# A change to a kernel

A Trainium2 kernel in raw Bass. Each change is traced through the code before it is run; then its result is given, and at the end why.

## The inputs

From the reference program:

~~~python
D_MODEL = 1024
BATCH = 1
SEQ = 1024
DEPTH = 1
D_MIX = D_MODEL
D_A = D_MIX // 2
D_B = D_MIX - D_A
HEAD_DIM = 64
N_GROUPS_A = D_A // HEAD_DIM
N_GROUPS_B = D_B // HEAD_DIM
K_SHORT = 3
K_CONFORMER = 31
K_FFN = 3
D_FF = 2816
D_IN = 3 * D_A + 2 * D_B
RMS_EPS = 1e-6
LN_EPS = 1e-5
DEPTH_2 = 2
N_A = DEPTH_2 // 2
N_B = DEPTH_2 - N_A
EXPAND = 2
A_WIDTH = EXPAND * D_MODEL
POOL_WINDOWS = (2, 4, 8, 16)
N_POOL_GROUPS = len(POOL_WINDOWS)
GROUP_WIDTH = A_WIDTH // N_POOL_GROUPS
N_HEADS = D_MODEL // HEAD_DIM
N_KV_HEADS = max(1, N_HEADS // 8)
GQA_GROUPS = N_HEADS // N_KV_HEADS
B_WIDTH = N_HEADS * HEAD_DIM
WINDOW = 128
BLOCK = 128
N_BUCKETS = 32
MAX_DISTANCE = 128
EPS = 1e-6
NEG_INF = -1e30
_drawn_inputs = setup_inputs
def setup_inputs(seed=0):
    out = dict(first_inputs(seed))
    for name, value in second_inputs(seed + 1).items():
        if name != "x":
            out[name + "_2"] = value
    return out
def setup_inputs(seed=0):
    import zlib
    import numpy as np
    out = dict(_drawn_inputs(seed))
    spreads = {}
    factors = {'conv_b_b': 4.085,
     'ln_b_b': 7.492,
     'norm_g_2': 4.152,
     'ada_b_2': 3.799,
     'a_scale_2': 3.038,
     'kv_norm_g_2': 8.0,
     'kv_ada_b_2': 8.0,
     'b_sinks_2': 64.0,
     'rel_bias_2': 3.25}
    for name, (base, spread) in spreads.items():
        noise = np.random.default_rng([zlib.crc32(name.encode()), seed]).standard_normal(out[name].shape)
        drawn = base * np.exp(spread * noise) if base else spread * noise
        out[name] = __import__('jax').numpy.asarray(drawn.astype(out[name].dtype))
    for name, factor in factors.items():
        out[name] = (out[name] * factor).astype(out[name].dtype)
    return out
~~~

## The kernel

This version passes the check below. Parts that the changes do not touch are left out, as marked.

~~~python
import math
from contextlib import ExitStack
import concourse.bass as bass
from concourse import mybir
P = 128
D = 1024
S = 1024
HALF = S // 2
KT = D // P
DM = 512
MT = DM // P
DFF = 2816
FT = DFF // P
TAPS = 31
POOL_WINDOWS = (2, 4, 8, 16)
GROUPS = len(POOL_WINDOWS)
HEADS, HD = 16, 64
BLOCK = 128
# ... lines 19 to 29 left out
NVEC = _at
# ... lines 31 to 33 left out
PAIR_PLACES = ([n % 3 for n in range(14)]
               + [2] + [0, 1, 2] * 10 + [0, 1]
               + [0, 1, 2, 0, 1, 2, 1] * GROUPS)
SLAB_PLACE = [2 * p + h for p in PAIR_PLACES for h in (0, 1)]
# ... lines 38 to 41 left out
FFN_SLAB, POOL_SLAB, ATT_SLAB = 28, 94, 150
# ... lines 43 to 50 left out
Z_TILE = Q_TILE + 16
def slab_ends():
    ends, t = [], 0
    def products(slabs, crossed=True):
# ... lines 55 to 100 left out
def build(nc, x_in, vec_in, slab_in, ada_in, c_in, rel_in, sink_in, row_scratch, skew_scratch, out):
# ... lines 102 to 104 left out
    with root:
        def sb(scope, name, shape, dt=f32):
            return scope.enter_context(nc.sbuf_tensor(name, shape, dt))
        def sem(name):
            return root.enter_context(nc.semaphore(name))
        X = sb(root, "stream", [P, KT, S])
        HH = sb(root, "norm_hi", [P, KT, S], f32r)
        HL = sb(root, "norm_lo", [P, KT, S], f32r)
        WH = [sb(root, f"w_hi{n}", [P, 1024], f32r) for n in range(6)]
        WL = [sb(root, f"w_lo{n}", [P, 1024], f32r) for n in range(6)]
        RAW = [sb(root, f"w_raw{n}", [P, 1024]) for n in range(2)]
        vec = sb(root, "vec", [P, NVEC])
        ones = sb(root, "ones", [P, P])
# ... lines 118 to 122 left out
        zero = sb(root, "zero", [P, 1])
# ... lines 124 to 131 left out
        stat_col = sb(root, "stat_column", [P, 2, 4])
        gain_sq = sb(root, "fin1_gain_squared", [P, KT])
        with ExitStack() as s:
            MYH = [sb(s, f"mix_y_hi{n}", [P, 2, S], f32r) for n in range(2)]
            MYL = [sb(s, f"mix_y_lo{n}", [P, 2, S], f32r) for n in range(2)]
            UB = [sb(s, f"glu{n}", [P, 1056]) for n in range(5)]
# ... lines 138 to 145 left out
        with ExitStack() as s:
# ... lines 147 to 151 left out
            T = [sb(s, f"temp{n}", [P, 1044]) for n in range(3)]
# ... lines 153 to 156 left out
                BIAS = sb(s2, "bias", [P, 8, 2 * BLOCK])
# ... lines 158 to 165 left out
        bank = [psum[:, n, :] for n in range(8)]
        ACC = psum[:, 6:8, :].rearrange("p a b -> p (a b)")
        vec_ready = sem("vec_ready")
        x_ready = [sem(f"x_ready{n}") for n in range(8)]
        rel_ready, sink_ready = sem("rel_ready"), sem("sink_ready")
        setup_done = sem("setup_done")
        distance_done, rows_out, skew_out = (sem(n) for n in ("distance_done", "rows_out", "skew_out"))
        bias_ready = [sem(f"bias_ready{n}") for n in range(4)]
        raw_ready = [sem(f"raw_ready{n}") for n in range(2)]
        keys_ready = sem("keys_ready")
        w_hi_done, slab_ready = sem("w_hi_done"), sem("slab_ready")
# ... lines 177 to 192 stand in the diff
                             "ln_scaled", "ln_silu"))
        f_conv, f_silu, f_mul, f_hi, f_lo = (sem(n) for n in ("f_conv", "f_silu", "f_mul", "f_hi", "f_lo"))
        c_loaded, c_ready, ada_loaded, ada_summed, ada_read = (
            sem(n) for n in ("c_loaded", "c_ready", "ada_loaded", "ada_summed", "ada_read"))
        gains_done = sem("gains_done")
        p_done, p_hi, p_lo, gy_hi, gy_lo = (sem(n) for n in ("p_done", "p_hi", "p_lo", "gy_hi", "gy_lo"))
        v_turned, v_hi, v_split, ident_zero, ident_done = (
            sem(n) for n in ("v_turned", "v_hi", "v_split", "ident_zero", "ident_done"))
        scored, biased, gap_done, exp_done, inv_done, normed, turned, turned_hi, turned_split, mixed, o_read = (
            sem(n) for n in ("scored", "biased", "gap_done", "exp_done", "inv_done", "normed", "turned",
                             "turned_hi", "turned_split", "mixed", "o_read"))
        az_done, ay_hi, ay_lo, out_done = sem("az_done"), sem("ay_hi"), sem("ay_lo"), sem("out_done")
        def hs(half):
# ... lines 206 to 223 stand in the diff
            return 1 if (u % 16) // 2 == 0 else 0
        def chunks(u, chunk=0):
            return sum(2 - first_chunk(w) for w in range(u)) + max(0, chunk - first_chunk(u))
# ... lines 227 to 239 stand in the diff
            if n == FFN:
                return v("ffn_g", k)
            if n == FIN1:
                return v("fin1_g", k)
            if n == FIN2:
                return v("fin2_g", k)
            at = KT * {POOL: 0, KV: 1, ATT: 2}[n] + k
            return gains[:, at:at + 1]
        def shift(n, k):
            if n not in (POOL, KV, ATT):
                return None
            at = {POOL: SHIFT0, KV: SHIFTKV, ATT: SHIFT1}[n] + k
            return mods[:, at:at + 1]
# ... lines 253 to 266 stand in the diff
                        sp.wait_ge(slab_ready, 2 * i + n - 1)
                        sp.dma_start(RAW[n][:, :], slab_in[2 * i + n + ahead, :, :]).then_inc(raw_ready[n], 16)
            load_slabs(2, LAST_GATE)
            load_slabs(LAST_GATE, LAST_GATE + 2, 2)
            load_slabs(LAST_GATE + 2, LAST_GATE + 4, -2)
            load_slabs(LAST_GATE + 4, ATT_SLAB)
            sp.wait_ge(slab_ready, ATT_SLAB - 1)
# ... lines 274 to 293 left out
        def _(gp):
# ... lines 295 to 306 left out
            def lows(first, last):
                for g in range(first, last):
                    lower(g, g, SLAB_PLACE[g])
# ... lines 310 to 312 left out
            def sums(n, free=None, first=0, last=16):
                if free:
                    gp.wait_ge(*free)
                base = SUMS_BEFORE[n]
                for m in range(first, last):
                    half, k = divmod(m, 8)
                    dst = sum_place(n, half)
                    if k == 0:
                        continue
                    gp.wait_ge(square_done, 16 * base + m + 1)
                    if k > 1:
                        gp.wait_ge(sum_done, 14 * base + 7 * half + k - 1)
                    nc.gpsimd.tensor_tensor(dst, squares(n, m - 1) if k == 1 else dst, squares(n, m), ALU.add
                                            ).then_inc(sum_done, 1)
            nc.gpsimd.memset(ident[:, :], 1.0).then_inc(ident_zero, 1)
# ... lines 328 to 347 stand in the diff
                            part = body(T[2], half)
                            if n > 1:
# ... lines 350 to 356 stand in the diff
                                            MYH[j // 2][:, j % 2, hs(half)].bitcast(f32), ALU.subtract).then_inc(my_lo, 1)
            for half in range(2):
                dst = body(T[2], half)
                for j in range(1, MT):
# ... lines 361 to 368 stand in the diff
                for n in range(FFN_SLAB + 6, FFN_SLAB + 12):
                    lower(n + 6 * i, n, SLAB_PLACE[n])
            lows(POOL_SLAB, POOL_SLAB + 2)
            sums(FIN1, (f_lo, FT + 1))
            lows(POOL_SLAB + 2, POOL_SLAB + 6)
            with gp.Fori(0, GROUPS - 1) as i:
# ... lines 375 to 393 left out
            for m in range(POOL_FROM, 16):
                gp.wait_ge(stream_gained, m - POOL_FROM + 1)
                gp.wait_ge(rstd_copied, 1)
                part = X[:, m - 8, hs(1)]
                nc.gpsimd.tensor_tensor(part, part, body(T[2], 1), ALU.mult).then_inc(pool_normed, 1)
        @block.tensor
        def _(pe):
            def products(dst, terms):
                for n, (wh, wl, xh, xl) in enumerate(terms):
                    nc.tensor.matmul(dst, wh, xh, start=n == 0, stop=False)
                    nc.tensor.matmul(dst, wh, xl, start=False, stop=False)
# ... lines 405 to 416 stand in the diff
                    pe.wait_ge(square_done, 16 * SUMS_BEFORE[FIN2] + 16)
                    terms = [(sum_place(n, half), ones), (squares(n, 15), ones)]
                elif n == POOL:
                    pe.wait_ge(gained_sum, 8 * half + 8)
                    terms = [(body(T[2], half), ones)]
                else:
                    pe.wait_ge(sum_done, sums)
                    terms = [(sum_place(n, half), ones)]
                columns(stat_bank(n, half), terms).then_inc(stat_done, 1)
            def columns(dst, terms):
                for b in range(4):
                    for n, (summed, weight) in enumerate(terms):
                        last = nc.tensor.matmul(dst[:, b:b + 1], summed[:, P * b:P * b + P], weight[:, 0:1],
                                                start=n == 0, stop=n == len(terms) - 1)
                return last
            def across(dst, half):
                for b in range(4):
                    last = nc.tensor.matmul(dst[:, P * b:P * b + P], stat_col[:, half, b:b + 1].to_broadcast([P, P]),
                                            ident[:, :], start=True, stop=True)
                return last
            def spread(n, half):
                pe.wait_ge(rstd_done, 2 * STATS_BEFORE[n] + half + 1)
                across(stat_bank(n, half), half).then_inc(spread_done, 1)
            def slab_tile(t, place, half, at=None):
                terms = []
                for k in range(KT):
                    cols = slice(P * k, P * k + P)
# ... lines 444 to 450 left out
                        pe.wait_ge(reader, count - 3 + j)
            def gated_pair(t, g, norm, before=()):
                pe.wait_ge(slab_ready, g + 2)
                place = SLAB_PLACE[g]
                for half in range(2):
# ... lines 456 to 464 stand in the diff
                                spread(norm, 1)
                        pe.wait_ge(lo_done, APPLIED_BEFORE[norm] + 8 * half + k + 1)
                        cols = slice(P * k, P * k + P)
                        xh, xl = HH[:, k, hs(half)], HL[:, k, hs(half)]
                        for n in range(2):
                            dst, wh, wl = bank[(t + 2 * half + n) % 4], WH[place + n][:, cols], WL[place + n][:, cols]
                            nc.tensor.matmul(dst, wh, xh, start=k == 0, stop=False)
                            nc.tensor.matmul(dst, wh, xl, start=False, stop=False)
                            last = nc.tensor.matmul(dst, wl, xh, start=False, stop=k == KT - 1)
                            if k == KT - 1:
                                last.then_inc(tiles, 1)
            def pair_job(t, g, place, own_base, before, crossed=True, part=range(4)):
                order = [(0, 0), (1, 0), (0, 1), (1, 1)] if crossed else [(0, 0), (0, 1), (1, 0), (1, 1)]
                for j in part:
                    n, half = order[j]
                    if j == 0:
                        pe.wait_ge(slab_ready, g + 1)
                    if n == 1 and order[j - 1][0] == 0 and j < 3:
                        pe.wait_ge(slab_ready, g + 2)
                    freed(j, act_read, own_base, before)
                    slab_tile(t + j, place + n, half)
            def down_job(t, g, place, own_base, before, yh, yl, norm=None, between=None):
                pe.wait_ge(slab_ready, g + 2)
                for j in range(16):
# ... lines 489 to 491 left out
                    if norm is not None and j == 11:
                        stat(norm, 0)
                    if norm is not None and j == 12:
                        spread(norm, 0)
                    freed(j, dve_read, own_base, before)
                    cols = slice(P * e, P * e + P)
                    products(bank[(t + j) % 4], [(WH[place + r][:, cols], WL[place + r][:, cols],
# ... lines 499 to 526 stand in the diff
                    pe.wait_ge(my_lo, 4 * n + (4 if n < 2 else 2 + 2 * (m // 8)))
            for n in range(4):
                down_job(OUT_TILE + 16 * n, 20 + 2 * n, SLAB_PLACE[20 + 2 * n], 16 * n,
                         [(dve_read, 16 * n)] if n else [(act_read, 40)], MYH[n % 2], MYL[n % 2],
                         norm=FFN if n == 3 else None, between=lambda m, n=n: out_between(n, m))
            gated_pair(FFN_TILE, FFN_SLAB, FFN, [(dve_read, 64)])
# ... lines 533 to 543 left out
            with pe.Fori(0, FFN_LOOPS - 1) as i:
# ... lines 545 to 548 left out
                for j in range(16):
                    half, e = divmod(j, 8)
                    freed(j, dve_read, d, [(act_read, a + 8)])
                    cols = slice(P * e, P * e + P)
# ... lines 553 to 564 left out
            down_job(t + 20, g + 4, SLAB_PLACE[g + 4], 224, [(dve_read, 224)], FYH[:, 1:3, :], FYL[:, 1:3, :],
                     norm=POOL, between=last_y)
# ... lines 567 to 715 left out
            for j in range(32):
# ... lines 717 to 725 left out
                place, cols = SLAB_PLACE[g + 2 * n], slice(P * e, P * e + P)
# ... lines 727 to 734 left out
        def _(act):
            loads = [0]
            def weight_hi(g, at, place, refill):
                if refill is not None:
                    act.wait_ge(tiles, refill)
                act.wait_ge(raw_ready[at % 2], 8 * (g - at % 2) + 16)
                nc.scalar.copy(WH[place][:, :], RAW[at % 2][:, :]).then_inc(w_hi_done, 1)
            def weight_his(first, last):
                for g in range(first, last):
# ... lines 744 to 756 stand in the diff
                elif half == 1:
                    act.wait_ge(sum_done, at + k - 1)
                if n == FIN1 and m >= 2:
                    act.wait_ge(gained_sum, m - 1)
                nc.scalar.activation(squares(n, m), X[:, k, hs(half)], ACT.Square).then_inc(square_done, 1)
            def load_roots():
                act.wait_ge(setup_done, 1)
                nc.scalar.activation(scrap[:, :], eps[:, 0:1], ACT.Sqrt).then_inc(table_loaded, 1)
                loads[0] += 1
                act.wait_ge(table_loaded, loads[0])
# ... lines 767 to 777 stand in the diff
                if shift(n, k) is None:
                    nc.scalar.copy(HH[:, k, hs(half)], piece(n, m)).then_inc(hi_done, 1)
                else:
                    nc.scalar.activation(HH[:, k, hs(half)], piece(n, m), ACT.Identity, bias=shift(n, k)
                                         ).then_inc(hi_done, 1)
# ... lines 783 to 795 left out
                for m in range(7, 16):
                    hi(n, m)
                    if between:
                        between(m)
            def read_tile(t, dst, func=ACT.Copy, scale=1.0):
# ... lines 801 to 836 stand in the diff
                    if j:
                        act.wait_ge(my_lo, 2 * j)
                    read_tile(t + half, body(T[0], half))
                for half in range(2):
                    if j:
# ... lines 842 to 863 stand in the diff
                                     scale=1.0 / DM).then_inc(ln_root, 1)
            for m, (half, j) in enumerate(LN_ORDER):
                if m % 2 == 0:
                    act.wait_ge(tiles, OUT_TILE + (16, 16, 24, 32)[m // 2])
                if m in (4, 6):
                    weight_his(22 + m, 24 + m)
# ... lines 870 to 1023 left out
            for u in range(32 + 4):
                if u < 4:
                    read_tile(Q_TILE + 12 + u, Q[:, 6 + u // 2, hs(u % 2)], scale=HD ** -0.5)
                if u >= 4:
# ... lines 1028 to 1032 left out
                    for side in range(2):
                        rows = slice(HD * side, HD * side + HD)
                        src = bank[2 + w % 2][HD * group:HD * group + HD, 2 * BLOCK * side:2 * BLOCK * side + 2 * BLOCK]
# ... lines 1036 to 1045 left out
                if u < 32:
                    lo = BLOCK if (u % 16) // 2 == 0 else 0
                    act.wait_ge(gap_done, u + 1)
                    for pos in range(4):
                        nc.scalar.activation(PB[u % 4][:, pos, lo:], PB[u % 4][:, pos, lo:], ACT.Exp,
                                             bias=neg_top[:, u % 4, pos:pos + 1],
# ... lines 1052 to 1080 left out
            def last_gain(m):
                part = X[:, m - 8, hs(1)]
# ... lines 1083 to 1089 left out
        @block.vector
        def _(dve):
            steps = [0]
            def step(ins):
                steps[0] += 1
                ins.then_inc(dve_step, 1)
# ... lines 1096 to 1115 stand in the diff
                dve.wait_ge(hi_done, APPLIED_BEFORE[n] + m + 1)
                src = piece(n, m)
                if shift(n, k) is None:
                    ins = nc.vector.tensor_tensor(HL[:, k, hs(half)], src, HH[:, k, hs(half)].bitcast(f32), ALU.subtract)
                else:
                    ins = nc.vector.scalar_tensor_tensor(HL[:, k, hs(half)], src, shift(n, k),
                                                         HH[:, k, hs(half)].bitcast(f32), ALU.add, ALU.subtract)
                ins.then_inc(lo_done, 1)
            def apply(n, first=0):
                for m in range(first, 16):
# ... lines 1126 to 1136 stand in the diff
                low(n, 15)
            def apply_early(n, j):
                if j == 10:
                    rstd(n, 0)
                if j >= 11:
                    scaled(n, j - 11)
                if j >= 12:
                    low(n, j - 12)
            def norm_stream(n, m):
# ... lines 1146 to 1148 left out
                part = X[:, k, hs(half)]
                r = stat_bank(n, half)
                nc.vector.scalar_tensor_tensor(part, part, gain(n, k), r, ALU.mult, ALU.mult).then_inc(stream_normed, 1)
            def add_down(t, b0, d, gate=None, behind=None):
                dve.wait_ge(dve_read, d)
                for j in range(16):
                    half, e = divmod(j, 8)
                    dve.wait_ge(tiles, t + j + 1)
                    part = X[:, e, hs(half)]
                    src = bank[(b0 + j) % 4]
                    if gate is None:
                        ins = nc.vector.tensor_tensor(part, src, part, ALU.add)
                    else:
                        ins = nc.vector.scalar_tensor_tensor(part, src, mods[:, gate + e:gate + e + 1], part,
# ... lines 1163 to 1182 left out
            dve.wait_ge(rel_ready, 16)
            first = 0
            for n in range(1, BLOCK + 1):
                if n == BLOCK or bucket_of(n) != bucket_of(first):
                    b = bucket_of(first)
                    last = nc.vector.tensor_copy(by_distance[:, 2 * BLOCK - n:2 * BLOCK - first],
# ... lines 1189 to 1197 stand in the diff
                    u = UB[j]
                    w = v("conv_b", TAPS * j + tap)
                    window = u[:, 1 + tap:1 + tap + S]
                    if tap == 0:
                        dve.wait_ge(glu_done, 2 * j + 2)
                        if j:
                            dve.wait_ge(conv_done, j)
                        step(nc.vector.tensor_scalar(ACC, window, w, v("conv_b_b", j), ALU.mult, ALU.add))
                    elif tap < TAPS - 1:
                        step(nc.vector.scalar_tensor_tensor(ACC, window, w, ACC, ALU.mult, ALU.add))
# ... lines 1208 to 1239 stand in the diff
                if n:
                    dve.wait_ge(dve_read, 16 * n)
                for m in range(16):
                    half, e = divmod(m, 8)
                    dve.wait_ge(tiles, OUT_TILE + 16 * n + m + 1)
                    part = X[:, e, hs(half)]
# ... lines 1246 to 1248 left out
            def centre(m):
                half, j = divmod(m, MT)
                dve.wait_ge(ln_sum, half + 1)
                c = body(UB[(j + 4) % 5], half)
                nc.vector.scalar_tensor_tensor(c, bank[4 + half], -1.0 / DM, c, ALU.mult, ALU.add).then_inc(ln_centred, 1)
# ... lines 1254 to 1256 left out
            def ln_scale(m):
                half, j = LN_ORDER[m]
                dve.wait_ge(ln_spread, half + 1)
                dve.wait_ge(ln_centred, 2 * MT)
                c = body(UB[(j + 4) % 5], half)
                nc.vector.tensor_tensor(c, c, bank[4 + half], ALU.mult).then_inc(ln_scaled, 1)
            def ln_low(m):
                half, j = LN_ORDER[m]
                dve.wait_ge(my_hi, 8 + m + 1)
# ... lines 1266 to 1275 stand in the diff
                elif m in (1, 2, 3):
                    ln_scale(m - 1)
                elif m in (4, 6, 8, 10):
                    ln_low((m - 4) // 2)
                elif m in (5, 7, 9, 11, 13):
# ... lines 1281 to 1292 left out
            def ffn_conv(f, a, first_step, taps, free=True, last=False):
# ... lines 1294 to 1299 left out
                ins = nc.vector.scalar_tensor_tensor(ACC, T[0][:, 16:16 + S], taps(1), ACC, ALU.mult, ALU.add)
# ... lines 1301 to 1371 left out
            def add_gained(m):
# ... lines 1373 to 1378 left out
                else:
                    dve.wait_ge(gained_sum, m)
                    ins = nc.vector.scalar_tensor_tensor(body(T[2], half) if k == KT - 1 else acc, squares(FIN1, m), g2, acc,
# ... lines 1382 to 1581 left out
    vec = np.concatenate([columns(norm_mix_g), taps(np.asarray(conv_a_w)[0]), taps(np.asarray(conv_b_w)[0]),
                          columns(conv_b_b), columns(ln_b_g), columns(ln_b_b), columns(norm_ffn_g),
                          taps(np.asarray(conv_ffn_w)[0]), columns(norm_final_g), columns(norm_g_2),
                          columns(ada_b_2), columns(kv_ada_b_2), columns(a_scale_2), columns(kv_norm_g_2),
                          columns(final_g_2)], axis=1)
# ... lines 1587 to 1607 left out
~~~

## The check

Each version is built for the chip and then run in the instruction-level simulator with its race detector on. The run must end, and the outputs must be finite and agree with the reference within bounds. A version can fail by a data race, a semaphore race, a deadlock, NaN or inf, wrong values, a read of memory that it has not written, or a refusal by the build. The simulator fills memory that was never written with NaN and refuses most reads of bytes that still belong to an earlier tile. The race detector takes semaphore waits and drains, with what follows from them, as order. Queue order serves between TensorE's matmuls and transposes, except in the row-tile case below; on another engine it does not order a compute instruction's write after an earlier compute instruction's read, whatever the distance. It also counts as data races, when nothing orders them, two engines on one PSUM bank and 32-partition quadrant, reads included; two matmuls from different row tiles of one tiling mode into one bank and quadrant; and two Pool instructions in which different Q7 cores both read or both write the same 16 partitions, the cores being counted from each operand's start partition. A wait on an engine's compute instruction covers its earlier compute instructions. Most reads of SBUF or PSUM bytes last written under another tensor's name are refused, padding included.

## Change 1, to the kernel above

~~~diff
--- before.py
+++ after.py
@@ -177,16 +177,18 @@
         tiles = sem("tiles")
         act_read, dve_read = sem("act_read"), sem("dve_read")
         dve_step = sem("dve_step")
-        mix_square, mix_summed = sem("mix_square"), sem("mix_summed")
+        plain_hi, plain_lo, first_scaled, first_gate = (
+            sem(n) for n in ("plain_hi", "plain_lo", "first_scaled", "first_gate"))
+        tap_made, tap_added = sem("tap_made"), sem("tap_added")
         square_done, sum_done, stat_done, root_done, rstd_done = (
             sem(n) for n in ("square_done", "sum_done", "stat_done", "root_done", "rstd_done"))
         table_loaded = sem("table_loaded")
         gained_sum, squared_gain = sem("gained_sum"), sem("squared_gain")
         spread_done, rstd_copied = sem("spread_done"), sem("rstd_copied")
-        taps_done, ln_pre, ln_spread = sem("taps_done"), sem("ln_pre"), sem("ln_spread")
+        ln_pre, ln_spread = sem("ln_pre"), sem("ln_spread")
         norm_done, hi_done, lo_done = sem("norm_done"), sem("hi_done"), sem("lo_done")
         stream_normed, pool_normed, stream_gained = sem("stream_normed"), sem("pool_normed"), sem("stream_gained")
-        glu_done, conv_done, first_tap = sem("glu_done"), sem("conv_done"), sem("first_tap")
+        glu_done, conv_done = sem("glu_done"), sem("conv_done")
         prod_done, my_done, my_hi, my_lo = sem("prod_done"), sem("my_done"), sem("my_hi"), sem("my_lo")
         ln_sum, ln_centred, ln_square, ln_added, ln_var, ln_root, ln_rstd, ln_scaled, ln_silu = (
             sem(n) for n in ("ln_sum", "ln_centred", "ln_square", "ln_added", "ln_var", "ln_root", "ln_rstd",
@@ -206,18 +208,14 @@
             return slice(HALF * half, HALF * half + HALF)
         def body(t, half=None):
             return t[:, 16:16 + S] if half is None else t[:, 16 + HALF * half:16 + HALF * half + HALF]
-        def slot(n):
-            return body(T[(n % 4) // 2], n % 2)
         def v(name, n=0):
             return vec[:, VEC[name] + n:VEC[name] + n + 1]
         MIX, FFN, FIN1, POOL, KV, ATT, FIN2 = range(7)
-        SUMS_BEFORE = {FFN: 0, FIN1: 1, KV: 2, FIN2: 3}
+        SUMS_BEFORE = {MIX: 0, FFN: 1, FIN1: 2, KV: 3, FIN2: 4}
         STATS_BEFORE = {MIX: 0, FFN: 1, POOL: 2, FIN1: 3, KV: 4, FIN2: 5}
         APPLIED_BEFORE = {MIX: 0, FFN: 16, FIN1: 32, POOL: 32, KV: 48, ATT: 64, FIN2: 80}
         def squares(n, m):
-            return body(T[0], m % 2)
-        def mix_squares(m):
-            return body(UB[(m % 8) // 2], m % 2)
+            return body(UB[4] if n == MIX else T[0], m % 2)
         POOL_FROM = 14
         LN_ORDER = [(half, 2 * pair + e) for pair in range(MT // 2) for half in range(2) for e in range(2)]
         def first_chunk(u):
@@ -227,13 +225,11 @@
         def sum_place(n, half):
             return SUM_PLAIN[:, hs(half)] if n == FIN1 else body(T[2], half)
         def piece(n, m):
-            if n != MIX:
-                return bank[6 + m % 2]
-            return body(T[1], m % 2) if m < 8 else slot(m)
+            return bank[6 + m % 2]
         def stat_bank(n, half):
             return bank[(6 if n == FIN1 else 4) + half]
         def spreads(n, half):
-            return 2 * STATS_BEFORE[n] - 2 + half + 1
+            return 2 * STATS_BEFORE[n] + half + 1
         def gain(n, k):
             if n == MIX:
                 return v("mix_g", k)
@@ -253,14 +249,17 @@
         block = root.enter_context(nc.Block())
         @block.sync
         def _(sp):
-            sp.dma_start(vec[:, :], vec_in).then_inc(vec_ready, 16)
-            for half in range(2):
-                for k in range(0, KT, 2):
-                    sp.dma_start(X[:, k:k + 2, hs(half)], x_in[:, k:k + 2, hs(half)]
-                                 ).then_inc(x_ready[(8 * half + k) // 2], 16)
-                if half == 0:
-                    for n in range(2):
-                        sp.dma_start(RAW[n][:, :], slab_in[n, :, :]).then_inc(raw_ready[n], 16)
+            def load_x(half, k):
+                sp.dma_start(X[:, k:k + 2, hs(half)], x_in[:, k:k + 2, hs(half)]
+                             ).then_inc(x_ready[(8 * half + k) // 2], 16)
+            sp.dma_start(RAW[0][:, :], slab_in[0, :, :]).then_inc(raw_ready[0], 16)
+            load_x(0, 0)
+            load_x(0, 2)
+            sp.dma_start(RAW[1][:, :], slab_in[1, :, :]).then_inc(raw_ready[1], 16)
+            load_x(0, 4)
+            load_x(0, 6)
+            for k in range(0, KT, 2):
+                load_x(1, k)
             def load_slabs(first, last, ahead=0):
                 with sp.Fori(first // 2, last // 2) as i:
                     for n in range(2):
@@ -328,20 +327,32 @@
             gp.wait_ge(ident_zero, 1)
             nc.gpsimd.affine_select(out=ident[:, :], in_=ident[:, :], compare_op=ALU.is_equal, fill=0.0, base=0,
                                     pattern=[[-1, P]], channel_multiplier=1).then_inc(ident_done, 1)
-            lows(0, 14)
+            gp.wait_ge(slab_ready, 2)
+            lows(2, 4)
+            sums(MIX, (sum_done, 7), first=8)
+            lows(4, 6)
             for j in range(MT):
-                if j:
-                    gp.wait_ge(my_done, 2 * j)
-                else:
-                    gp.wait_ge(norm_done, 16)
+                for half in range(2):
+                    if j:
+                        gp.wait_ge(act_read, 4 * j + 2 * half + 2)
+                    else:
+                        gp.wait_ge(first_gate, half + 1)
+                    nc.gpsimd.tensor_tensor(body(UB[j], half), body(T[1], half), body(T[0], half), ALU.mult
+                                            ).then_inc(glu_done, 1)
+                lows(6 + 2 * j, 8 + 2 * j)
+            for j in range(MT):
                 for half in range(2):
                     gp.wait_ge(act_read, 16 + 6 * j + 3 + half)
                     nc.gpsimd.tensor_tensor(body(T[2], half), body(T[0], half), body(T[1], half), ALU.mult
                                             ).then_inc(prod_done, 1)
+                for n in range(2):
+                    gp.wait_ge(tap_made, 3 * j + n + 2)
+                    nc.gpsimd.tensor_tensor(body(T[0]), body(T[0]), body(T[1]), ALU.add).then_inc(tap_added, 1)
+                    if n == 0:
+                        lows(14 + 3 * j, 15 + 3 * j)
                 if j < MT - 1:
-                    lows(14 + 3 * j, 17 + 3 * j)
+                    lows(15 + 3 * j, 17 + 3 * j)
                 else:
-                    gp.wait_ge(taps_done, MT)
                     for n in range(1, MT):
                         gp.wait_ge(conv_done, n + 1)
                         for half in range(2):
@@ -350,7 +361,12 @@
                                 gp.wait_ge(ln_pre, 2 * n - 3 + half)
                             nc.gpsimd.tensor_tensor(part, body(UB[4], half) if n == 1 else part,
                                                     body(UB[(n + 4) % 5], half), ALU.add).then_inc(ln_pre, 1)
-                    lows(23, 24)
+                for half in range(2):
+                    gp.wait_ge(act_read, 16 + 6 * j + 5 + half)
+                    y = body(T[0], half)
+                    nc.gpsimd.tensor_tensor(y, y, body(T[1], half), ALU.mult).then_inc(my_done, 1)
+                if j == MT - 1:
+                    lows(24, 25)
                 for half in range(2):
                     gp.wait_ge(my_hi, 2 * j + half + 1)
                     nc.gpsimd.tensor_tensor(MYL[j // 2][:, j % 2, hs(half)], body(T[0], half),
@@ -361,8 +377,9 @@
                     gp.wait_ge(ln_square, MT * half + j + 1)
                     if j > 1:
                         gp.wait_ge(ln_added, 3 * half + j - 1)
-                    nc.gpsimd.tensor_tensor(dst, slot(0) if j == 1 else dst, slot(j), ALU.add).then_inc(ln_added, 1)
-            lows(24, FFN_SLAB + 2)
+                    nc.gpsimd.tensor_tensor(dst, body(UB[3], 0) if j == 1 else dst, body(UB[3], j % 2), ALU.add
+                                            ).then_inc(ln_added, 1)
+            lows(25, FFN_SLAB + 2)
             sums(FFN)
             lows(FFN_SLAB + 2, FFN_SLAB + 6)
             with gp.Fori(0, FFN_LOOPS) as i:
@@ -405,12 +422,6 @@
                     last = nc.tensor.matmul(dst, wl, xh, start=False, stop=n == len(terms) - 1)
                 return last
             def stat(n, half):
-                if n == MIX:
-                    for k in range(KT):
-                        pe.wait_ge(mix_square, 8 * half + k + 1)
-                        nc.tensor.matmul(bank[4 + half], ones[:, :], mix_squares(8 * half + k), start=k == 0,
-                                         stop=k == KT - 1).then_inc(mix_summed if k < KT - 1 else stat_done, 1)
-                    return
                 sums = 14 * SUMS_BEFORE[n] + 7 * half + 7 if n != POOL else 0
                 if n == FIN2 and half:
                     pe.wait_ge(sum_done, sums - 1)
@@ -456,9 +467,7 @@
                     for reader, count in before:
                         pe.wait_ge(reader, count - 2 + 2 * half)
                     for k in range(KT):
-                        if half == 0 and norm == MIX and k == 3:
-                            stat(norm, 1)
-                        if half == 0 and norm not in (MIX, ATT):
+                        if half == 0 and norm != ATT:
                             if k == 4:
                                 stat(norm, 1)
                             if k == 6:
@@ -499,28 +508,40 @@
                                                   yh[:, r, hs(half)], yl[:, r, hs(half)]) for r in range(2)]
                              ).then_inc(tiles, 1)
             pe.wait_ge(setup_done, 1)
-            stat(MIX, 0)
-            gated_pair(0, 0, MIX)
-            for n in range(1, 4):
+            pe.wait_ge(ident_done, 1)
+            for j, (n, half) in enumerate([(0, 0), (1, 0), (0, 1), (1, 1)]):
+                pe.wait_ge(slab_ready, n + 1)
+                for k in range(KT):
+                    if j == 3 and k == 0:
+                        stat(MIX, 0)
+                    if j == 3 and k == 4:
+                        spread(MIX, 0)
+                    pe.wait_ge(plain_lo, 8 * half + k + 1)
+                    cols = slice(P * k, P * k + P)
+                    wh, wl, xh, xl = WH[n][:, cols], WL[n][:, cols], HH[:, k, hs(half)], HL[:, k, hs(half)]
+                    nc.tensor.matmul(bank[2 * half + n], wh, xh, start=k == 0, stop=False)
+                    nc.tensor.matmul(bank[2 * half + n], wh, xl, start=False, stop=False)
+                    last = nc.tensor.matmul(bank[2 * half + n], wl, xh, start=False, stop=k == KT - 1)
+                last.then_inc(tiles, 1)
+            gated_pair(4, 2, MIX, [(act_read, 4)])
+            for n in range(2, 4):
                 pair_job(4 * n, 2 * n, SLAB_PLACE[2 * n], 4 * n, [(act_read, 4 * n)])
             for n in range(6):
                 pair_job(16 + 4 * n, 8 + 2 * n, SLAB_PLACE[8 + 2 * n], 16 + 4 * n, [(act_read, 16 + 4 * n)],
-                         crossed=False)
+                         crossed=False, part=range(3 if n == 5 else 4))
             def ln_sums(n, m):
-                if (n, m) == (0, 4):
-                    for half in range(2):
-                        pe.wait_ge(ln_pre, 2 * MT - 3 + half)
-                        nc.tensor.matmul(bank[4 + half], ones[:, :], body(T[2], half), start=True, stop=True
-                                         ).then_inc(ln_sum, 1)
                 if (n, m) in ((0, 13), (0, 15)):
                     half = m // 15
                     pe.wait_ge(ln_added, 3 * half + 3)
                     columns(bank[4 + half], [(body(T[2], half), ones)]).then_inc(ln_var, 1)
                 if (n, m) in ((0, 15), (1, 2)):
                     half = n
-                    pe.wait_ge(ident_done, 1)
                     pe.wait_ge(ln_rstd, half + 1)
                     across(bank[4 + half], half).then_inc(ln_spread, 1)
+            for half in range(2):
+                pe.wait_ge(ln_pre, 2 * MT - 3 + half)
+                nc.tensor.matmul(bank[4 + half], ones[:, :], body(T[2], half), start=True, stop=True).then_inc(ln_sum, 1)
+            pair_job(36, 18, SLAB_PLACE[18], 36, [(act_read, 36)], crossed=False, part=(3,))
             def out_between(n, m):
                 ln_sums(n, m)
                 if m % 8 == 0:
@@ -744,13 +765,6 @@
                     weight_hi(g, g, SLAB_PLACE[g], refill_after(g) if g >= 6 else None)
             def square(n, m):
                 half, k = divmod(m, 8)
-                if n == MIX:
-                    if half and k < KT - 1:
-                        act.wait_ge(mix_summed, k + 1)
-                    elif half:
-                        act.wait_ge(stat_done, 1)
-                    nc.scalar.activation(mix_squares(m), X[:, k, hs(half)], ACT.Square).then_inc(mix_square, 1)
-                    return
                 at = 14 * SUMS_BEFORE[n] + 7 * half
                 if k >= 2:
                     act.wait_ge(sum_done, at + k - 2 + (1 if k == 2 else 0))
@@ -767,11 +781,8 @@
             def mean_root(n, half):
                 act.wait_ge(stat_done, 2 * STATS_BEFORE[n] + half + 1)
                 bias = eps[:, 2:3] if n == POOL else eps[:, 0:1]
-                if n == MIX:
-                    dst, src = sum_place(n, half), bank[4 + half]
-                else:
-                    dst, src = stat_col[:, half, :], stat_bank(n, half)[:, 0:4]
-                nc.scalar.activation(dst, src, ACT.Sqrt, bias=bias, scale=1.0 / D).then_inc(root_done, 1)
+                nc.scalar.activation(stat_col[:, half, :], stat_bank(n, half)[:, 0:4], ACT.Sqrt, bias=bias, scale=1.0 / D
+                                     ).then_inc(root_done, 1)
             def hi(n, m):
                 half, k = divmod(m, 8)
                 act.wait_ge(norm_done, APPLIED_BEFORE[n] + m + 1)
@@ -801,36 +812,63 @@
                 count, b = t if isinstance(t, tuple) else (t, t % 4)
                 act.wait_ge(tiles, count + 1)
                 nc.scalar.activation(dst, bank[b], func, scale=scale).then_inc(act_read, 1)
+            act.dma_start(vec[:, :], vec_in).then_inc(vec_ready, 16)
             act.dma_start(rel[:, :], rel_in).then_inc(rel_ready, 16)
             act.dma_start(sinks[:, :], sink_in).then_inc(sink_ready, 16)
-            load_roots()
-            for m in range(16):
+            def plain(m):
+                half, k = divmod(m, 8)
                 if m % 2 == 0:
                     act.wait_ge(x_ready[m // 2], 16)
+                nc.scalar.activation(HH[:, k, hs(half)], X[:, k, hs(half)], ACT.Identity, bias=zero[:, :],
+                                     scale=v("mix_g", k)).then_inc(plain_hi, 1)
+            def first_sigmoid(half):
+                act.wait_ge(first_scaled, half + 1)
+                nc.scalar.activation(body(T[0], half), body(T[0], half), ACT.Sigmoid).then_inc(first_gate, 1)
+            load_roots()
+            weight_his(0, 1)
+            act.wait_ge(vec_ready, 16)
+            for m in range(16):
+                plain(m)
+                if m == 3:
+                    weight_his(1, 2)
+            for m in range(8):
                 square(MIX, m)
-                if m == 7:
-                    weight_his(0, 2)
-                if m == 9:
+            weight_his(2, 4)
+            for m in range(8, 16):
+                square(MIX, m)
+                if m in (9, 11):
+                    read_tile((m - 9) // 2, body(T[1 - (m - 9) // 2], 0))
+                if m == 10:
                     mean_root(MIX, 0)
             for m in range(16):
+                if m % 8 == 0:
+                    act.wait_ge(tiles, 2 + m // 4)
                 hi(MIX, m)
                 if m == 4:
                     mean_root(MIX, 1)
-                if m in (7, 9, 11, 13):
-                    weight_his((m - 3) // 2, (m - 1) // 2)
+                if m in (5, 7):
+                    weight_his((m + 3) // 2, (m + 5) // 2)
+                if m == 9:
+                    for n in range(2):
+                        read_tile(2 + n, body(T[1 - n], 1))
+                if m == 13:
+                    first_sigmoid(0)
+            first_sigmoid(1)
             act.wait_ge(distance_done, 1)
             act.dma_start(row_scratch, by_distance[:, :]).then_inc(rows_out, 16)
-            act.wait_ge(lo_done, 16)
-            for j in range(MT):
+            weight_his(6, 8)
+            for j in range(1, MT):
                 for half in range(2):
-                    if j:
-                        act.wait_ge(glu_done, 2 * (j - 1) + half + 1)
+                    act.wait_ge(glu_done, 2 * (j - 1) + half + 1)
                     read_tile(4 * j + 2 * half, body(T[1], half))
                     read_tile(4 * j + 2 * half + 1, body(T[0], half), ACT.Sigmoid)
                 weight_his(6 + 2 * j, 8 + 2 * j)
             act.wait_ge(rows_out, 16)
             act.dma_start(skew_scratch, row_scratch.unsqueeze(1).to_broadcast([HEADS, P, RLEN])).then_inc(skew_out, 16)
             act.wait_ge(glu_done, 2 * MT)
+            def tap(j, n):
+                nc.scalar.activation(body(T[min(n, 1)]), T[2][:, 15 + n:15 + n + S], ACT.Identity, bias=zero[:, :],
+                                     scale=v("conv_a", 3 * j + n)).then_inc(tap_made, 1)
             for j in range(MT):
                 t = 16 + 6 * j
                 for half in range(2):
@@ -842,22 +880,24 @@
                         act.wait_ge(my_done, 2 * j)
                     read_tile(t + 2 + half, body(T[1], half))
                 act.wait_ge(prod_done, 2 * j + 2)
-                nc.scalar.activation(body(T[0]), T[2][:, 15:15 + S], ACT.Identity, bias=zero[:, :],
-                                     scale=v("conv_a", 3 * j)).then_inc(first_tap, 1)
+                tap(j, 0)
+                tap(j, 1)
+                weight_his(14 + 3 * j, 15 + 3 * j)
+                act.wait_ge(tap_added, 2 * j + 1)
+                tap(j, 2)
+                act.wait_ge(tap_added, 2 * j + 2)
                 for half in range(2):
                     read_tile(t + 4 + half, body(T[1], half))
-                weight_his(14 + 3 * j, 17 + 3 * j)
+                weight_his(15 + 3 * j, 17 + 3 * j)
                 for half in range(2):
                     act.wait_ge(my_done, 2 * j + half + 1)
                     nc.scalar.copy(MYH[j // 2][:, j % 2, hs(half)], body(T[0], half)).then_inc(my_hi, 1)
             for half in range(2):
                 for j in range(MT):
                     act.wait_ge(ln_centred, MT * half + j + 1)
-                    if half == 0:
-                        act.wait_ge(my_lo, 8)
-                    else:
-                        act.wait_ge(ln_added, max(j, 1))
-                    nc.scalar.activation(slot(j), body(UB[(j + 4) % 5], half), ACT.Square).then_inc(ln_square, 1)
+                    if half or j > 1:
+                        act.wait_ge(ln_added, (max(j - 1, 1) if half == 0 else 3 + max(j - 1, 1)) if j > 1 else 3)
+                    nc.scalar.activation(body(UB[3], j % 2), body(UB[(j + 4) % 5], half), ACT.Square).then_inc(ln_square, 1)
             for half in range(2):
                 act.wait_ge(ln_var, half + 1)
                 nc.scalar.activation(stat_col[:, half, :], bank[4 + half][:, 0:4], ACT.Sqrt, bias=eps[:, 1:2],
@@ -1096,20 +1136,14 @@
                 dve.wait_ge(dve_step, steps[0])
             def rstd(n, half):
                 dve.wait_ge(root_done, 2 * STATS_BEFORE[n] + half + 1)
-                dst = sum_place(n, half) if n == MIX else stat_col[:, half, :]
-                nc.vector.reciprocal(dst, dst).then_inc(rstd_done, 1)
+                nc.vector.reciprocal(stat_col[:, half, :], stat_col[:, half, :]).then_inc(rstd_done, 1)
             def scaled(n, m):
                 half, k = divmod(m, 8)
-                if k == 0 and n == MIX:
-                    dve.wait_ge(rstd_done, half + 1)
-                elif k == 0:
+                if k == 0:
                     dve.wait_ge(spread_done, spreads(KV if n == ATT else n, half))
-                if n == MIX and m >= 10:
-                    dve.wait_ge(lo_done, APPLIED_BEFORE[n] + m - 3)
-                elif (2 <= m < 8) if n == MIX else (m >= 2 or n == ATT):
+                if m >= 2 or n == ATT:
                     dve.wait_ge(lo_done, APPLIED_BEFORE[n] + m - 1)
-                nc.vector.scalar_tensor_tensor(piece(n, m), X[:, k, hs(half)], gain(n, k),
-                                               body(T[2], half) if n == MIX else bank[4 + half],
+                nc.vector.scalar_tensor_tensor(piece(n, m), X[:, k, hs(half)], gain(n, k), bank[4 + half],
                                                ALU.mult, ALU.mult).then_inc(norm_done, 1)
             def low(n, m):
                 half, k = divmod(m, 8)
@@ -1126,11 +1160,11 @@
                     if m == 8 and n != ATT:
                         low(n, 7)
                         if n == MIX:
-                            rstd(n, 1)
+                            first_scale(0)
                         scaled(n, 8)
                         continue
                     scaled(n, m)
-                    if m == 7 and n not in (MIX, ATT):
+                    if m == 7 and n != ATT:
                         rstd(n, 1)
                     if m:
                         low(n, m - 1)
@@ -1189,9 +1223,36 @@
                                                  rel[:, b:b + 1].to_broadcast([HEADS, n - first]))
                     first = n
             last.then_inc(distance_done, 1)
+            def plain_low(m):
+                half, k = divmod(m, 8)
+                dve.wait_ge(plain_hi, m + 1)
+                nc.vector.scalar_tensor_tensor(HL[:, k, hs(half)], X[:, k, hs(half)], v("mix_g", k),
+                                               HH[:, k, hs(half)].bitcast(f32), ALU.mult, ALU.subtract
+                                               ).then_inc(plain_lo, 1)
+            def slab_low(g):
+                dve.wait_ge(w_hi_done, g + 1)
+                nc.vector.tensor_tensor(WL[g][:, :], RAW[g][:, :], WH[g][:, :].bitcast(f32), ALU.subtract
+                                        ).then_inc(slab_ready, 1)
+            slab_low(0)
+            for m in range(16):
+                plain_low(m)
+                if m == 3:
+                    slab_low(1)
+            for m in range(1, 8):
+                dve.wait_ge(square_done, m + 1)
+                if m > 1:
+                    dve.wait_ge(sum_done, m - 1)
+                dst = body(T[2], 0)
+                nc.vector.tensor_tensor(dst, squares(MIX, 0) if m == 1 else dst, squares(MIX, m), ALU.add
+                                        ).then_inc(sum_done, 1)
             rstd(MIX, 0)
-            dve.wait_ge(vec_ready, 16)
+            def first_scale(half):
+                dve.wait_ge(act_read, 2 * half + 2)
+                nc.vector.tensor_tensor(body(T[1], half), body(T[1], half), bank[4 + half], ALU.mult)
+                nc.vector.tensor_tensor(body(T[0], half), body(T[0], half), bank[4 + half], ALU.mult
+                                        ).then_inc(first_scaled, 1)
             apply(MIX)
+            first_scale(1)
             def conv_taps(first, last):
                 for n in range(first, last):
                     j, tap = divmod(n, TAPS)
@@ -1208,32 +1269,7 @@
                     else:
                         nc.vector.scalar_tensor_tensor(body(UB[(j + 4) % 5]), window, w, ACC, ALU.mult, ALU.add
                                                        ).then_inc(conv_done, 1)
-            UNIT_TAPS = 15
-            for j in range(MT):
-                for half in range(2):
-                    dve.wait_ge(act_read, 4 * j + 2 * half + 2)
-                    nc.vector.tensor_tensor(body(UB[j], half), body(T[1], half), body(T[0], half), ALU.mult
-                                            ).then_inc(glu_done, 1)
-                conv_taps(UNIT_TAPS * j, UNIT_TAPS * j + UNIT_TAPS)
-            rest = MT * TAPS - MT * UNIT_TAPS
-            turns = [MT * UNIT_TAPS + rest * n // (3 * MT) for n in range(3 * MT + 1)]
-            for j in range(MT):
-                conv_taps(*turns[3 * j:3 * j + 2])
-                conv_taps(*turns[3 * j + 1:3 * j + 3])
-                dve.wait_ge(first_tap, j + 1)
-                step(nc.vector.scalar_tensor_tensor(body(T[0]), T[2][:, 16:16 + S], v("conv_a", 3 * j + 1), body(T[0]),
-                                                    ALU.mult, ALU.add))
-                nc.vector.scalar_tensor_tensor(body(T[0]), T[2][:, 17:17 + S], v("conv_a", 3 * j + 2), body(T[0]),
-                                               ALU.mult, ALU.add).then_inc(taps_done, 1)
-                dve.wait_ge(taps_done, j + 1)
-                if j == MT - 1:
-                    conv_taps(*turns[3 * j + 2:3 * j + 4])
-                for half in range(2):
-                    dve.wait_ge(act_read, 16 + 6 * j + 5 + half)
-                    y = body(T[0], half)
-                    nc.vector.tensor_tensor(y, y, body(T[1], half), ALU.mult).then_inc(my_done, 1)
-                if j < MT - 1:
-                    conv_taps(*turns[3 * j + 2:3 * j + 4])
+            conv_taps(0, MT * TAPS)
             for n in range(8):
                 dve.wait_ge(x_ready[n], 16)
             def add_out(n, behind=None):
@@ -1266,10 +1302,10 @@
                 nc.vector.tensor_tensor(MYL[j // 2][:, j % 2, hs(half)], body(UB[(j + 4) % 5], half),
                                         MYH[j // 2][:, j % 2, hs(half)].bitcast(f32), ALU.subtract).then_inc(my_lo, 1)
             def behind_first(m):
-                if 4 <= m < 12:
-                    centre(m - 4)
-                elif m == 13:
+                if m == 13:
                     ln_rstds(0)
+            for m in range(2 * MT):
+                centre(m)
             def behind_second(m):
                 if m == 0:
                     ln_rstds(1)
~~~

### Trace

1. Inventory, in diff order.
 - Semaphores: mix_*, taps_done and first_tap go; plain_hi/lo, first_scaled, first_gate, tap_made and tap_added come.
 - Helpers: MIX joins SUMS_BEFORE, so the others move up by one; MIX squares go to UB[4]; `piece` is always bank 6/7; `spreads` drops its -2.
 - SP: slabs 0 and 1 interleave with x; vec moves to the ACT queue.
 - Pool: MIX half-1 sums, the GLU products, two tap adds, the my products, LN sums from UB[3], and a new `lows` order.
 - PE: four plain tiles (banks 0-3), column stats for MIX, ln_sum before tile 39.
 - ACT: plain, squares, first_sigmoid, three taps, LN squares into UB[3].
 - DVE: plain_low, slab_low, half-0 sums, first_scale, one uninterrupted conv, early centre.

2. Sum counters. DVE runs m=1..7 and brings sum_done to 7. Pool's `sums(MIX, (sum_done, 7), first=8)` waits 7, skips m=8, and adds m=9 (square_done 10) through m=15, ending at 14. Only DVE can produce values 1..7, so no wait is ambiguous. FFN with base 1 starts from 14 and 16, which is exactly what MIX leaves.

3. Does a square overwrite a UB[4] half too soon? m=2 waits sum_done 1, after the add of m=0 and 1. m=4 waits 2, after place 0 was read by add 2. m=8 waits 7+0-1=6, and add 6 was place 0's last reader. m=9 waits 7. m=10 waits 8, Pool's first add. All hold.

4. slab_ready now has two incrementers. slab_low(0) and slab_low(1) give 1 and 2; Pool has `gp.wait_ge(slab_ready, 2)` before slab 2. SP's waits `2*i+n-1` of 1 and 2 (slabs 2 and 3) are met by DVE only, after RAW's readers: ACT's copy is ordered by w_hi_done. Closed.

5. vec and x. The DVE wait on vec_ready is deleted. The first printed DVE read of vec is plain_low, after plain_hi; ACT waited vec_ready 16 and x_ready[m//2] before that `plain`. The order is transitive. `zero` is written in left-out lines; ACT passes `setup_done` in load_roots first, and nothing printed contradicts that it covers `zero`.

6. Plain tiles. j=0..3 go to banks 0,1,2,3 with tile counts 1..4. At j=3, stat(MIX,0) needs sum_done 7 and spread(MIX,0) needs rstd_done 1. The latter needs mean_root at square m=10, which needs sum_done 8 from Pool, whose lows(2,4) need only w_hi 2 and 3, copied before square 8. ACT's reads of tiles 0 and 1 need tile counts 1 and 2, earlier on PE. No cycle.

7. HH and HL rewrite. hi(0) waits tiles 2 and hi(8) waits tiles 4, so PE has finished with each half. HL follows hi_done. The gated pair at t=4 writes banks 0,1 after act_read 2 and banks 2,3 after act_read 4; the latter comes from ACT after hi(9). hi(9) needs scaled(9), which needs spread_done 2; PE issues that at k=6 of half 0, before its act_read 4 wait. stat(MIX,1) at k=4 needs lo_done 4, while ACT reaches mean_root after hi(4), available by then. No deadlock.

8. First gate. Tile 0 goes to T[1] and tile 1 to T[0] (half 0); tiles 2 and 3 likewise for half 1. first_scale waits act_read 2 or 4 and reads bank 4+half after spread. Its increment on the second product covers the first. ACT then applies Sigmoid to T[0], and Pool multiplies after first_gate. Scaling the output column by rstd equals normalising the input, so the values agree. T[1] is rewritten for j=1 after glu_done half+1.

9. Banks 6/7. Could conv's first ACC write race with low(15)'s read of bank 7? tap 0 waits glu_done 2, from first_gate 2, from first_scaled 2, issued by DVE after low(15). ACT's hi(15) precedes low(15). That wait closes it.

10. Conv. The last tap of j=0 writes UB[4]; Pool's square reads there precede stat(MIX,1), whose spread DVE has waited for. j=1 writes UB[0], whose windows were read in steps each waited for. Tap 0 of j waits conv_done j before rewriting ACC. Pool's GLUs depend on ACT, not on conv, so glu_done 8 arrives.

11. Taps. Pool's first add waits tap_made 3j+2 (taps 0 and 1). ACT rewrites T[1] with tap 2 after tap_added 2j+1. Pool's second add waits 3j+3, which also implies its own first add finished. ACT reads the next tile into T[1] after 2j+2, and Pool's product waits act_read 16+6j+5, so its T[0] read follows the second add. Next trip: T[0] is rewritten after my_lo 2j, T[1] after my_done 2j. Windows 15, 16, 17 carry weights 3j, 3j+1, 3j+2, as the deleted lines did.

12. Slab order. Pool: 2-5, 6-13, then 14|15,16 up to 20|21,22, then 23, 24, 25 on. ACT: 0..7, 8..13, 14|15,16, ..., 23|24,25. For slab 25 the raw load needs slab_ready 24, met once Pool lowered 23, before the second tap add. Slab 24/25 refills need tiles of slabs 18/19, at most 40, and ACT has read tile 39 by then.

13. ln_sum before tile 39. PE waits ln_pre 5 and 6, which need all of conv and Pool's j=3 adds. Pool issues those before its act_read 39/40 waits, and conv needs nothing from ACT here. Tile 39 then waits act_read 36-3+3=36, already reached. Pool's T[2] write follows tap_made 12, after tap 2's read. No cycle.

14. LN squares. UB[3] is conv input only (outputs are UB[4],0,1,2), and ACT waits ln_centred, past conv. Half 0: j=2 waits ln_added 1, j=3 waits 2. Half 1: 3, 3, 4, 5. Each half of UB[3] has been read by then. Pool's rewrite of T[2] follows ln_square, which follows ln_sum. The removed my_lo 8 wait is not lost: FFN squares in T[0] come after ACT's ln_added waits, and Pool's increments follow its my_lo reads.

15. Banks 4/5. ln_sum overwrites the MIX spread after conv_done, hence after DVE's reads; ln_var follows ln_added, after centre. ln_rstds(0) at m=13 and PE's ln_var at j=13 agree: between(13) precedes that tile and needs only ACT and Pool.

16. No printed fault survives. The riskiest access is conv's first write to ACC over the norm pieces, closed by `dve.wait_ge(glu_done, 2 * j + 2)`. Remaining doubt lies in left-out lines (the setup memsets, lines that use the shifted counts). The forecast is a pass.

Verdict before the run: it passes the check (chance of passing: 82 in 100).

### Result

The version passed the check.

## Why change 1 passed

A near version deadlocked:

~~~text
DeadlockException: Deadlock detected!
simulate(): machine quiescent with 56 timeline(s) still parked — deadlock:
  core 0 I-10539: parked on SemWait { wait: SyncWait { sync_type: semaphore, id: 158, ant_name: Some("ln_sum"), wait_mode: sem_ge_imm, wait_value: Some(1), wait_reg: None }, receive_overhead_ns: 7 }
  core 0 I-12840: parked on SemWait { wait: SyncWait { sync_type: semaphore, id: 123, ant_name: Some("slab_ready"), wait_mode: sem_ge_reg, wait_value: None, wait_reg: Some("SP_tmp_69") }, receive_overhead_ns: 0 }
[cut]
~~~

From that version to this one:

~~~diff
--- before.py
+++ after.py
@@ -353,9 +353,5 @@
                 if j < MT - 1:
                     lows(15 + 3 * j, 17 + 3 * j)
-                for half in range(2):
-                    gp.wait_ge(act_read, 16 + 6 * j + 5 + half)
-                    y = body(T[0], half)
-                    nc.gpsimd.tensor_tensor(y, y, body(T[1], half), ALU.mult).then_inc(my_done, 1)
-                if j == MT - 1:
+                else:
                     for n in range(1, MT):
                         gp.wait_ge(conv_done, n + 1)
@@ -366,4 +362,9 @@
                             nc.gpsimd.tensor_tensor(part, body(UB[4], half) if n == 1 else part,
                                                     body(UB[(n + 4) % 5], half), ALU.add).then_inc(ln_pre, 1)
+                for half in range(2):
+                    gp.wait_ge(act_read, 16 + 6 * j + 5 + half)
+                    y = body(T[0], half)
+                    nc.gpsimd.tensor_tensor(y, y, body(T[1], half), ALU.mult).then_inc(my_done, 1)
+                if j == MT - 1:
                     lows(24, 25)
                 for half in range(2):
~~~

The easiest place to break is the last Pool trip, j = 3. PE now issues the two ln_sum matmuls ahead of `pair_job(36, 18, SLAB_PLACE[18], 36, [(act_read, 36)], crossed=False, part=(3,))`, which makes tile 39. They wait `2 * MT - 3 + half`, ln_pre 5 and 6, and only Pool's adds raise ln_pre.

In this version those adds stand in the `else:` branch, before `gp.wait_ge(act_read, 16 + 6 * j + 5 + half)`, which asks 39 and 40. They need conv_done up to 4 and the taps, not tile 39. So PE passes, tile 39 appears, ACT reads it, and the products run.

The near version puts that wait first. Its act_read 40 needs ACT's read of tile 39, which needs tiles 40; PE withholds that tile until ln_pre 5 and 6, which Pool has not reached. The rule comes from the code: each engine's stream blocks at its own wait.

The message shows a waiter on ln_sum 1, which in the printed code is DVE's `centre`, and one on slab_ready. The latter likely follows from Pool stopping before `lows(24, 25)`. The Pool, ACT and PE entries are cut, but the differing lines contain only this Pool reordering.

On a chip. No chip run of this version is shown, and a pass in the simulator leaves that open.

The trace in hindsight. The forecast was right. Step 13 decided it: "Pool issues those before its act_read 39/40 waits" is the very order the near version lacks.

Step 10 is false in "whose windows were read in steps each waited for": 30 of the 31 taps are steps; the last raises conv_done and is covered by tap 0's wait on conv_done j.

Step 15 is false in "needs only ACT and Pool": ACT's squares also wait ln_centred, raised by DVE's `centre`, which is issued before the output additions.

Step 16 names conv's first ACC write as riskiest; the run points to step 13's order.

Steps 5, 12 and 15 leaned on left-out lines (setup, refill counts, the call of `between`); the pass settles these for the simulator.

To carry over. When a change moves a reduction ahead of the last tile on PE, check that the engine feeding the reduction does not first wait, through another engine's read, for that same tile.
